# A change to a kernel

A Trainium2 kernel in Tile. Each change is traced through the code before it is run; then its result is given, and at the end why.

## The inputs

From the reference program:

~~~python
D_MODEL = 1024
BATCH = 1
SEQ = 512
DEPTH = 1
RET_HEADS = 4
RET_V_DIM = D_MODEL // 2 // RET_HEADS
RET_QK_DIM = RET_V_DIM // 2
RET_CHUNK = 128
ATT_HEAD_DIM = 64
ATT_HEADS = D_MODEL // 2 // ATT_HEAD_DIM
DILATED_CONFIGS = ((128, 1), (512, 4), (2048, 16))
N_EXPERTS = 16
EC_CAPACITY_FACTOR = 2
D_FF_EXPERT = 2048
RET_QK_W = RET_HEADS * RET_QK_DIM
RET_V_W = RET_HEADS * RET_V_DIM
ATT_W = ATT_HEADS * ATT_HEAD_DIM
MIX_WIDTH = RET_V_W + ATT_W
IN_PROJ_WIDTH = 2 * RET_QK_W + 2 * RET_V_W + 3 * ATT_W
RMS_EPS = 1e-6
GN_EPS = 1e-5
MASK_VALUE = -1e30
kernel_name = "hybrid_retention_dilated_attn_ec_moe"
_drawn_inputs = setup_inputs
def setup_inputs(seed: int = 0) -> dict:
    key = jax.random.key(seed)
    ks = jax.random.split(key, 20)
    f32 = jnp.float32
    D, F, E = D_MODEL, D_FF_EXPERT, N_EXPERTS
    nrm = lambda k, shape, s: jax.random.normal(k, shape, f32) * s
    base_logit = jnp.log(2.0 ** (5.0 + jnp.arange(RET_HEADS, dtype=f32)) - 1.0)
    return {
        "x": nrm(ks[0], (BATCH, SEQ, D), 1.0),
        "c": nrm(ks[1], (BATCH, D), 1.0),
        "w_ada": nrm(ks[2], (DEPTH, D, 6 * D), 0.5 * D ** -0.5),
        "b_ada": nrm(ks[3], (DEPTH, 6 * D), 0.01),
        "g_pre_mix": 1.0 + nrm(ks[4], (DEPTH, D), 0.01),
        "g_post_mix": 1.0 + nrm(ks[5], (DEPTH, D), 0.01),
        "g_pre_ffn": 1.0 + nrm(ks[6], (DEPTH, D), 0.01),
        "g_post_ffn": 1.0 + nrm(ks[7], (DEPTH, D), 0.01),
        "w_in": nrm(ks[8], (DEPTH, D, IN_PROJ_WIDTH), D ** -0.5),
        "ret_decay_fwd": base_logit[None] + nrm(ks[9], (DEPTH, RET_HEADS), 0.1),
        "ret_decay_bwd": base_logit[None] + nrm(ks[10], (DEPTH, RET_HEADS), 0.1),
        "w_out": nrm(ks[11], (DEPTH, MIX_WIDTH, D), MIX_WIDTH ** -0.5),
        "w_router": nrm(ks[12], (DEPTH, D, E), D ** -0.5),
        "w_gate_e": nrm(ks[13], (DEPTH, E, D, F), D ** -0.5),
        "w_up_e": nrm(ks[14], (DEPTH, E, D, F), D ** -0.5),
        "w_down_e": nrm(ks[15], (DEPTH, E, F, D), F ** -0.5),
    }
def setup_inputs(seed=0):
    import zlib
    import numpy as np
    out = dict(_drawn_inputs(seed))
    spreads = {}
    factors = {'g_pre_mix': 4.082, 'g_post_mix': 3.37, 'g_post_ffn': 8.0}
    for name, (base, spread) in spreads.items():
        noise = np.random.default_rng([zlib.crc32(name.encode()), seed]).standard_normal(out[name].shape)
        drawn = base * np.exp(spread * noise) if base else spread * noise
        out[name] = __import__('jax').numpy.asarray(drawn.astype(out[name].dtype))
    for name, factor in factors.items():
        out[name] = (out[name] * factor).astype(out[name].dtype)
    return out
~~~

## The kernel

This version passes the check below.

~~~python
from contextlib import ExitStack
import numpy as np
import concourse.bass as bass
import concourse.tile as tile
from concourse import mybir
from concourse.masks import make_identity
from concourse._compat import with_exitstack
F32 = mybir.dt.float32
BF16 = mybir.dt.bfloat16
F32R = mybir.dt.float32r
AF = mybir.ActivationFunctionType
ALU = mybir.AluOpType
AX = mybir.AxisListType
P = 128
S = 512
NT = S // P
D = 1024
KC = D // P
AH = 8
DH = 64
E = 16
CAP = 64
RMS_EPS = 1e-6
GN_EPS = 1e-5
XW = 896
BIG = 1e30
C_C, C_B, C_GPM, C_GQM, C_GPF, C_GQF = 0, 8, 56, 64, 72, 80
NCOL = 88
M_SHM, M_SCM, M_GM, M_SHF, M_SCF, M_GF = range(6)
RQ, RK, RV, RG, AQ, AK, AV = 0, 256, 512, 1024, 1536, 2048, 2560
N_A, N_B, N_C = 3, 3, 10
WARM = 18
WARM2 = 60
@with_exitstack
def layer(ctx, tc, x, c, w_ada, b_ada, g_pre_mix, g_post_mix, g_pre_ffn, g_post_ffn,
          w_in, dec_f, dec_b, w_out, w_router, w_gate, w_up, w_down,
          delta_c, abias_c, iota_c, out):
    nc = tc.nc
    PSUM = bass.MemoryType.PSUM
    def pool(stack, name, bufs=1, **kw):
        return stack.enter_context(tc.tile_pool(name=name, bufs=bufs, reuse_waits="tile", **kw))
    x_t = x.rearrange("(t p) d -> p t d", p=P)
    out_t = out.rearrange("(t p) d -> p t d", p=P)
    const = pool(ctx, "const")
    ring_a = pool(ctx, "ring_a", N_A)
    yx_pool = pool(ctx, "yx")
    rows = const.tile([NCOL, P], F32, name="rows")
    nc.sync.dma_start(rows[C_C:C_C + KC], c.rearrange("(k p) -> k p", p=P))
    ident = const.tile([P, P], F32, name="ident")
    make_identity(nc, ident)
    ones = const.tile([P, 2], F32, name="ones")
    nc.vector.memset(ones, 1.0)
    ones_r = const.tile([P, 2], F32R, name="ones_r")
    nc.vector.tensor_copy(ones_r, ones)
    mhalf = const.tile([P, 1], F32, name="mhalf")
    nc.vector.memset(mhalf, -0.5)
    iota = const.tile([P, CAP], F32, name="iota")
    nc.scalar.dma_start(iota, iota_c.partition_broadcast(P))
    wr = const.tile([P, KC, E], F32, name="wr")
    nc.scalar.dma_start(wr, w_router.rearrange("(k p) e -> p k e", p=P))
    col = const.tile([P, NCOL], F32, name="col")
    sc = const.tile([P, KC], F32, name="sc")
    mod = const.tile([P, 48], F32, name="mod")
    yx = yx_pool.tile([P, 4096], F32, name="yx")
    yT = yx.rearrange("p (k s) -> p k s", k=KC)
    x1 = yx.rearrange("p (t d) -> p t d", t=NT)
    def rsqrt(pl, ss, n, eps, name, width=1):
        v = pl.tile([P, width], F32, name=name + "v")
        nc.vector.tensor_scalar(v, ss, 1.0 / n, eps, ALU.mult, ALU.add)
        r = pl.tile([P, width], F32, name=name)
        nc.gpsimd.tensor_tensor(r, v, mhalf[:, 0:1].to_broadcast([P, width]), ALU.pow)
        return r
    def rows_of(dst, o, bank):
        for n in range(2):
            b = bank()
            for j in range(4):
                cj = o + 4 * n + j
                nc.tensor.matmul(b[:, P * j:P * j + P], lhsT=mod[:, cj:cj + 1].to_broadcast([P, P]), rhs=ident, start=True, stop=True)
            nc.scalar.copy(dst[:, 512 * n:512 * n + 512], b)
    def mm3(o, l, r, start, stop):
        nc.tensor.matmul(o, lhsT=l[0], rhs=r[0], start=start, stop=False)
        nc.tensor.matmul(o, lhsT=l[0], rhs=r[1], start=False, stop=False)
        nc.tensor.matmul(o, lhsT=l[1], rhs=r[0], start=False, stop=stop)
    def split(hi, lo, src):
        nc.scalar.copy(hi, src)
        nc.vector.tensor_tensor(lo, src, hi, ALU.subtract)
    cp, cm, cr = ExitStack(), ExitStack(), ExitStack()
    w512 = pool(cm, "w512", 6)
    sm = pool(cm, "sm", 4)
    hpool = pool(cr, "hpool", side="right")
    wsp = pool(cr, "wsp", 3, side="right")
    hhi = hpool.tile([P, KC, S], F32R, name="hhi")
    hlo = hpool.tile([P, KC, S], F32R, name="hlo")
    xpool = ExitStack()
    pa = pool(xpool, "pa", side="right")
    xT = pa.tile([P, KC, S], F32, name="xT")
    ce = ExitStack()
    px = pool(ce, "px", side="right")
    ca = ExitStack()
    pb = pool(ca, "pb")
    ring_x = pool(ca, "ring_x", 7)
    selm = pb.tile([P, 2], F32, name="selm")
    nc.gpsimd.memset(selm, 0.0)
    for m in range(2):
        nc.gpsimd.memset(selm[64 * m:64 * m + 1, m:m + 1], 1.0)
        nc.gpsimd.memset(selm[64 * m + 32:64 * m + 33, m:m + 1], 1.0)
    BLOCKS = ((0, 1), (1, 1), (2, 2), (4, 2), (6, 2))
    slots = {}
    def load_block(i):
        k0, nk = BLOCKS[i]
        n = P * nk
        ws = []
        for m in range(2):
            w = ring_x.tile([P, KC, n], F32, name="w")
            c0 = 1024 * m + P * k0
            nc.sync.dma_start(w, w_ada[:, c0:c0 + n].rearrange("(k p) n -> p k n", p=P))
            ws.append(w)
        w = ring_x.tile([P, nk, 768], F32, name="w")
        rws = slice(P * k0, P * (k0 + nk))
        for o, a, n in ((0, AV, 512), (512, AQ, 128), (640, AK, 128)):
            nc.sync.dma_start(w[:, :, o:o + n], w_in[rws, a:a + n].rearrange("(k p) n -> p k n", p=P))
        slots[i] = (ws, w)
    xs = px.tile([P, NT, D], F32, name="xs")
    for t in range(NT):
        nc.sync.dma_start(xs[:, t], x_t[:, t])
    load_block(0)
    for o, v in ((C_B, b_ada), (C_GPM, g_pre_mix), (C_GQM, g_post_mix), (C_GPF, g_pre_ffn), (C_GQF, g_post_ffn)):
        n = v.shape[0] // P
        nc.scalar.dma_start(rows[o:o + n], v.rearrange("(k p) -> k p", p=P))
    load_block(1)
    psp = pool(cp, "psp", 1, space=PSUM)
    def bank_at(shape=(P, 512)):
        return psp.tile(list(shape), F32, name="at", bufs=4)
    def bank_pj():
        return psp.tile([P, 2, 512], F32, name="pj", bufs=2)
    wm = pb.tile([P, 512], BF16, name="wm")
    nc.vector.memset(wm, 0.0)
    wb = bank_pj()
    for i in range(WARM):
        nc.tensor.matmul(wb[:, i % 2], lhsT=wm[:, :P], rhs=wm, start=True, stop=True)
    ct = bank_at()
    nc.tensor.transpose(ct[:, :NCOL], rows, ident[:NCOL, :NCOL])
    nc.vector.tensor_copy(col, ct[:, :NCOL])
    nc.scalar.activation(sc, col[:, C_C:C_C + KC], AF.Silu)
    ss = px.tile([P, NT], F32, name="ss")
    for t in range(NT):
        junk = px.tile([P, D], BF16, name="junk", bufs=2)
        nc.scalar.activation(junk, xs[:, t], AF.Square, accum_out=ss[:, t:t + 1])
        r = rsqrt(px, ss[:, t:t + 1], D, RMS_EPS, f"r0{t}")
        nc.vector.tensor_scalar(xs[:, t], xs[:, t], r, None, ALU.mult)
    def x_chunk(k):
        tp = bank_at()
        for t in range(NT):
            nc.tensor.transpose(tp[:, P * t:P * t + P], xs[:, t, P * k:P * k + P], ident)
        if k % 2:
            nc.vector.tensor_copy(xT[:, k], tp)
        else:
            nc.scalar.copy(xT[:, k], tp)
    def mod_mm(i):
        k0, nk = BLOCKS[i]
        n = P * nk
        ws = slots[i][0]
        for k in range(KC):
            for m in range(2):
                o = 64 * m + 32 * (k % 2)
                nc.tensor.matmul(ada[o:o + 1, :n], lhsT=sc[:, k:k + 1], rhs=ws[m][:, k], start=(k < 2), stop=(k >= 6), tile_position=(0, o))
        ev = pb.tile([P, 256], F32, name="ev", bufs=2)
        nc.scalar.copy(ev[:, :n], ada[:, :n])
        return ev
    def mod_cols(i, ev):
        k0, nk = BLOCKS[i]
        mc = bank_at()
        for q in range(nk):
            nc.tensor.matmul(mc[:, 2 * q:2 * q + 2], lhsT=ev[:, P * q:P * q + P], rhs=selm, start=True, stop=True)
        j = slice(k0, k0 + nk)
        j8 = slice(8 + k0, 8 + k0 + nk)
        nc.vector.tensor_tensor(mod[:, j], mc[:, 0:2 * nk:2], col[:, C_B + k0:C_B + k0 + nk], ALU.add)
        nc.vector.tensor_tensor(mod[:, j8], mc[:, 1:2 * nk:2], col[:, C_B + 8 + k0:C_B + 8 + k0 + nk], ALU.add)
        nc.vector.scalar_tensor_tensor(mod[:, j8], mod[:, j8], 1.0, col[:, C_GPM + k0:C_GPM + k0 + nk], ALU.add, ALU.mult)
    def h_chunk(k):
        h = w512.tile([P, S], F32, name="w5")
        nc.scalar.activation(hhi[:, k], xT[:, k], AF.Identity, bias=mod[:, k:k + 1], scale=mod[:, 8 + k:9 + k])
        nc.vector.tensor_scalar(h, xT[:, k], mod[:, 8 + k:9 + k], mod[:, k:k + 1], ALU.mult, ALU.add)
        nc.vector.tensor_tensor(hlo[:, k], h, hhi[:, k], ALU.subtract)
    def wsplit(raw, shape):
        hi = wsp.tile([P] + shape, F32R, name="hi")
        lo = wsp.tile([P] + shape, F32R, name="lo")
        split(hi, lo, raw)
        return hi, lo
    def hparts(k, f=slice(0, S)):
        return hhi[:, k, f], hlo[:, k, f]
    x_chunk(0)
    x_chunk(1)
    x_chunk(2)
    ada = bank_at()
    nc.vector.memset(ada, 0.0)
    mod_cols(0, mod_mm(0))
    pj = [bank_pj(), bank_pj()]
    av_banks = [pj[0][:, 0], pj[0][:, 1], pj[1][:, 0], pj[1][:, 1]]
    qk_banks = [bank_at(), bank_at()]
    ev = mod_mm(1)
    for i, (k0, nk) in enumerate(BLOCKS):
        for q in range(nk):
            k = k0 + q
            h_chunk(k)
            w = slots[i][1]
            wn = wsplit(w[:, q, 0:512], [512])
            hi = pb.tile([P, 256], F32R, name="hi2", bufs=2)
            lo = pb.tile([P, 256], F32R, name="lo2", bufs=2)
            split(hi, lo, w[:, q, 512:768])
            if q == nk - 1 and i + 1 < len(BLOCKS):
                mod_cols(i + 1, ev)
            for t in range(NT):
                mm3(av_banks[t], hparts(k, slice(P * t, P * t + P)), wn, k == 0, k == KC - 1)
            for j, b in enumerate(qk_banks):
                f = slice(P * j, P * j + P)
                mm3(b, (hi[:, f], lo[:, f]), hparts(k), k == 0, k == KC - 1)
            if k + 3 < KC:
                x_chunk(k + 3)
                if k + 3 == KC - 1:
                    ce.close()
        if i + 2 < len(BLOCKS):
            load_block(i + 2)
            ev = mod_mm(i + 2)
    ca.close()
    xpool.close()
    def ada_block(j, n=512):
        acc = sm.tile([P, n], F32, name="acc", bufs=1)
        for i in range(2):
            w = ring_a.tile([P, 4, n], F32, name="w")
            nc.sync.dma_start(w, w_ada[512 * i:512 * i + 512, P * j:P * j + n].rearrange("(k p) n -> p k n", p=P))
            for k in range(4):
                if i == 0 and k == 0:
                    nc.vector.tensor_scalar(acc, w[:, 0], sc[:, 0:1], None, ALU.mult)
                else:
                    nc.vector.scalar_tensor_tensor(acc, w[:, k], sc[:, 4 * i + k:4 * i + k + 1], acc, ALU.mult, ALU.add)
                yield 1
        ah = w512.tile([P, n], F32R, name="ah", tag="w5")
        al = w512.tile([P, n], F32R, name="al", tag="w5")
        split(ah, al, acc)
        yield 1
        b = bank_at()
        m = n // P
        for i in range(m):
            f = slice(P * i, P * i + P)
            nc.tensor.matmul(b[:, 2 * i:2 * i + 2], lhsT=ah[:, f], rhs=ones_r, start=True, stop=False)
            nc.tensor.matmul(b[:, 2 * i:2 * i + 2], lhsT=al[:, f], rhs=ones_r, start=False, stop=True)
        nc.vector.tensor_tensor(mod[:, j:j + m], b[:, 0:2 * m:2], col[:, C_B + j:C_B + j + m], ALU.add)
    late = pool(cm, "late")
    tabs = pool(cm, "tabs", 3)
    rg = late.tile([P, NT, 512], F32, name="rg")
    rv = late.tile([P, NT, 512], F32, name="rv")
    delta = late.tile([P, XW], F32, name="delta")
    z = late.tile([P, 64], F32, name="z")
    cq = ExitStack()
    qk = pool(cq, "qk", 2, side="right")
    pts = pool(cq, "pts", 2, side="right")
    av = pts.tile([P, NT, 512], F32, name="av", bufs=1)
    def qk_evac(pl, bq, bk, scale, name):
        qs = pl.tile([P, 2, S], F32R, name="qs" + name)
        kh = pl.tile([P, 2, S], F32R, name="kh" + name)
        kl = pl.tile([P, 2, S], F32R, name="kl" + name)
        for e in range(2):
            u = slice(DH * e, DH * e + DH)
            v = slice(DH * (1 - e), DH * (1 - e) + DH)
            nc.gpsimd.memset(kl[v, e].bitcast(F32), 0.0)
            nc.scalar.activation(qs[u, e], bq[u], AF.Copy, scale=scale)
            nc.vector.scalar_tensor_tensor(qs[v, e], bq[u], scale, qs[u, e], ALU.mult, ALU.subtract)
            nc.scalar.copy(kh[u, e], bk[u])
            nc.vector.tensor_tensor(kl[u, e], bk[u], kh[u, e], ALU.subtract)
            nc.scalar.copy(kh[v, e], bk[u])
        return qs, kh, kl
    def load_cols(cols):
        w = ring_a.tile([P, KC, 256], F32, name="w")
        o = 0
        for (a, n) in cols:
            nc.sync.dma_start(w[:, :, o:o + n], w_in[:, a:a + n].rearrange("(k p) n -> p k n", p=P))
            o += n
        return w
    def proj_pair(q0, k0, done):
        w = load_cols([(q0, P), (k0, P)])
        b = bank_pj()
        for kk in range(0, KC, 2):
            hi, lo = wsplit(w[:, kk:kk + 2], [2, 256])
            for i in range(2):
                k = kk + i
                for j in range(2):
                    f = slice(P * j, P * j + P)
                    mm3(b[:, j], (hi[:, i, f], lo[:, i, f]), hparts(k), k == 0, k == KC - 1)
                yield 1.28
        done(b[:, 0], b[:, 1])
        yield 0
    def proj_half(c0, done):
        w = load_cols([(c0, 256)])
        b = bank_pj().rearrange("p a (b n) -> p (a b) n", n=256)
        for kk in range(0, KC, 2):
            hi, lo = wsplit(w[:, kk:kk + 2], [2, 256])
            for i in range(2):
                k = kk + i
                for t in range(NT):
                    mm3(b[:, t], hparts(k, slice(P * t, P * t + P)), (hi[:, i], lo[:, i]), k == 0 and t % 2 == 0, k == KC - 1 and t % 2 == 1)
                yield 1.28
        done(b)
        yield 0
    ready = {}
    def attention():
        def scores(hp, e, a, st):
            h = 2 * hp + e
            qs, kh, kl = ready[hp]
            if a == 0:
                st["bias"] = tabs.tile([P, XW], F32, name="tab")
                nc.sync.dma_start(st["bias"], abias_c[h])
                if e == 0:
                    for n in ("den", "rden", "mm"):
                        st[n] = sm.tile([P, 8], F32, name=n)
            i = 4 * e + a
            f = slice(P * a, P * a + P)
            sp = bank_at()
            nc.tensor.matmul(sp, lhsT=qs[:, e, f], rhs=kh[:, e], start=True, stop=False)
            nc.tensor.matmul(sp, lhsT=qs[:, e, f], rhs=kl[:, e], start=False, stop=True)
            mm, den, rden = st["mm"], st["den"], st["rden"]
            t = w512.tile([P, 512], F32, name="w5")
            nc.vector.tensor_tensor_reduce(t, sp, st["bias"][:, 384 - P * a:896 - P * a], 1.0, 3e38, ALU.add, ALU.min, mm[:, i:i + 1])
            p = w512.tile([P, 512], F32, name="w5")
            nc.scalar.activation(p, t, AF.Exp, bias=mm[:, i:i + 1], scale=-1.0, accum_out=den[:, i:i + 1])
            nc.vector.reciprocal(rden[:, i:i + 1], den[:, i:i + 1])
            nc.gpsimd.tensor_scalar(p, p, rden[:, i:i + 1], 1.0, ALU.mult, ALU.mult)
            return p
        def turn(hp, e, a, p):
            if a == 0:
                PT[hp, e] = pts.tile([P, NT, S], F32, name="pT")
            f = slice(P * a, P * a + P)
            tp = bank_at((P, NT, P))
            for j in range(NT):
                nc.tensor.transpose(tp[:, j], p[:, P * j:P * j + P], ident)
            if a == 0:
                nc.vector.tensor_copy(PT[hp, e][:, :, f], tp)
            else:
                nc.scalar.copy(PT[hp, e][:, :, f], tp)
        def values(hp):
            o = bank_at()
            for j in range(NT):
                for e in range(2):
                    h = 2 * hp + e
                    nc.tensor.matmul(o[DH * e:DH * e + DH], lhsT=av[:, j, DH * h:DH * h + DH], rhs=PT[hp, e][:, j],
                                     start=(j == 0), stop=(j == NT - 1), tile_position=(0, DH * e))
            nc.vector.tensor_copy(yT[:, 4 + hp], o)
        st, queue, PT, pend = {}, [], {}, None
        for hp in range(4):
            while hp not in ready:
                yield None
            for e in range(2):
                for a in range(NT):
                    if pend is not None:
                        values(pend)
                        pend = None
                        yield 1.8
                    if len(queue) >= 2:
                        d = queue.pop(0)
                        turn(*d)
                        if d[1:3] == (1, 3):
                            pend = d[0]
                    queue.append((hp, e, a, scores(hp, e, a, st)))
                    yield 0.86
        while queue:
            turn(*queue.pop(0))
            yield 0.43
        yield 0.5
        values(3)
        yield 1.8
    zz = [z[:, 8 * i:8 * i + 8] for i in range(8)]
    nlg, lg = zz[5], zz[6]
    def decays():
        nc.sync.dma_start(delta, delta_c)
        nc.sync.dma_start(zz[0][:, 0:4], dec_f.partition_broadcast(P))
        nc.sync.dma_start(zz[0][:, 4:8], dec_b.partition_broadcast(P))
        nc.vector.tensor_scalar(zz[4], zz[0], -1.0, None, ALU.mult)
        nc.vector.tensor_tensor(zz[1], zz[0], zz[4], ALU.min)
        nc.scalar.activation(zz[1], zz[1], AF.Exp)
        nc.vector.tensor_scalar(zz[2], zz[1], 2.0, None, ALU.add)
        nc.vector.reciprocal(zz[2], zz[2])
        nc.vector.tensor_tensor(zz[1], zz[1], zz[2], ALU.mult)
        nc.vector.tensor_tensor(zz[2], zz[1], zz[1], ALU.mult)
        nc.vector.memset(zz[3], 2.0 / 19.0)
        for m in range(8, -1, -1):
            nc.vector.tensor_tensor(zz[3], zz[3], zz[2], ALU.mult)
            nc.vector.tensor_scalar(zz[3], zz[3], 2.0 / (2 * m + 1), None, ALU.add)
        nc.vector.tensor_tensor(zz[3], zz[3], zz[1], ALU.mult)
        nc.vector.tensor_scalar(zz[4], zz[4], 0.0, None, ALU.max)
        nc.vector.tensor_tensor(nlg, zz[4], zz[3], ALU.add)
        nc.vector.tensor_scalar(lg, nlg, -1.0, None, ALU.mult)
    def retention():
        pend = []
        def fin(h, yn):
            nc.vector.tensor_tensor(yn, yn, rg[:, :, P * h:P * h + P], ALU.mult)
            tp = bank_at()
            for t in range(NT):
                nc.tensor.transpose(tp[:, P * t:P * t + P], yn[:, t], ident)
            nc.scalar.copy(yT[:, h], tp)
        for h in range(4):
            while "r%d" % (h // 2) not in ready or "rv%d" % (h // 2) not in ready:
                yield None
            e = h % 2
            qs, kh, kl = ready["r%d" % (h // 2)]
            v = tabs.tile([P, XW], F32, name="tab")
            nc.vector.tensor_scalar(v, delta, 0.0, None, ALU.min)
            u = tabs.tile([P, XW], F32, name="tab")
            nc.vector.tensor_scalar(u, delta, 0.0, lg[:, h:h + 1], ALU.max, ALU.mult)
            nc.vector.scalar_tensor_tensor(u, v, nlg[:, 4 + h:5 + h], u, ALU.mult, ALU.add)
            nc.scalar.activation(u, u, AF.Exp)
            As = []
            for a in range(NT):
                f = slice(P * a, P * a + P)
                sp = bank_at()
                nc.tensor.matmul(sp, lhsT=kh[:, e, f], rhs=qs[:, e], start=True, stop=False)
                nc.tensor.matmul(sp, lhsT=kl[:, e, f], rhs=qs[:, e], start=False, stop=True)
                A = w512.tile([P, 512], F32, name="w5")
                nc.vector.tensor_tensor(A, sp, u[:, 384 - P * a:896 - P * a], ALU.mult)
                As.append(A)
                yield 0.43
            if pend and "rg%d" % (pend[0][0] // 2) in ready:
                fin(*pend.pop(0))
                yield 0.43
            y = bank_at((P, NT, P))
            for t in range(NT):
                for a in range(NT):
                    nc.tensor.matmul(y[:, t], lhsT=As[a][:, P * t:P * t + P], rhs=rv[:, a, P * h:P * h + P], start=(a == 0), stop=(a == NT - 1))
                yield 0.87
            st = sm.tile([P, NT, 6], F32, name="st")
            mv = sm.tile([P, NT, 2], F32, name="mv")
            for t in range(NT):
                nc.vector.bn_stats(st[:, t], y[:, t])
            for t in range(NT):
                nc.vector.bn_aggr(mv[:, t], st[:, t])
            rs = sm.tile([P, NT], F32, name="rs")
            nc.vector.tensor_scalar(mv[:, :, 1], mv[:, :, 1], GN_EPS, None, ALU.add)
            nc.gpsimd.tensor_tensor(rs, mv[:, :, 1], mhalf[:, 0:1].to_broadcast([P, NT]), ALU.pow)
            yn = late.tile([P, NT, P], F32, name="yn", bufs=1)
            for t in range(NT):
                nc.vector.tensor_scalar(yn[:, t], y[:, t], mv[:, t, 0:1], rs[:, t:t + 1], ALU.subtract, ALU.mult)
            pend.append((h, yn))
        while pend:
            while "rg%d" % (pend[0][0] // 2) not in ready:
                yield None
            yield 0.5
            fin(*pend.pop(0))
            yield 0.5
    def chain(*gens):
        for g in gens:
            yield from g
    def weave(main, *sides):
        debt = [0.0] * len(sides)
        for dt in main:
            for i, (g, rate) in enumerate(sides):
                debt[i] += (dt or 0) * rate
                while debt[i] > 0:
                    v = next(g, "end")
                    if v == "end":
                        debt[i] = -1e9
                    elif v is None:
                        debt[i] = min(debt[i], 0.0)
                        break
                    else:
                        debt[i] -= v
    def flush(g):
        for _ in g:
            pass
    def set_ready(name, v=True):
        ready[name] = v
    set_ready(0, qk_evac(qk, qk_banks[0], qk_banks[1], -0.125, ""))
    for t in range(NT):
        if t % 2:
            nc.vector.tensor_copy(av[:, t], av_banks[t])
        else:
            nc.scalar.copy(av[:, t], av_banks[t])
    def att_pair(hp):
        return proj_pair(AQ + P * hp, AK + P * hp, lambda q, k: set_ready(hp, qk_evac(qk, q, k, -0.125, "")))
    def ret_pair(r):
        return proj_pair(RQ + P * r, RK + P * r, lambda q, k: set_ready("r%d" % r, qk_evac(late, q, k, 0.125, "r%d" % r)))
    def rv_half(i):
        def done(b):
            nc.scalar.copy(rv[:, :, 256 * i:256 * i + 256], b)
            set_ready("rv%d" % i)
        return proj_half(RV + 256 * i, done)
    def rg_half(i):
        def done(b):
            nc.scalar.activation(rg[:, :, 256 * i:256 * i + 256], b, AF.Silu)
            set_ready("rg%d" % i)
        return proj_half(RG + 256 * i, done)
    att = attention()
    adas = chain(*[ada_block(j) for j in range(16, 48, 4)])
    weave(chain(att_pair(1), ret_pair(0), att_pair(2), rv_half(0), att_pair(3), ret_pair(1), rv_half(1)), (att, 0.6), (adas, 0.9))
    decays()
    ret = retention()
    weave(chain(rg_half(0), rg_half(1)), (att, 0.6), (ret, 0.5), (adas, 0.9))
    flush(att)
    flush(adas)
    cq.close()
    cw = ExitStack()
    pwa = pool(cw, "pwa", side="right")
    wo = {}
    def wo_split(pl, i):
        w = ring_a.tile([P, 2, D], F32, name="w")
        nc.sync.dma_start(w, w_out[256 * i:256 * i + 256].rearrange("(k p) n -> p k n", p=P))
        for j in range(2):
            hi = pl.tile([P, D], F32R, name=f"wohi{2 * i + j}")
            lo = pl.tile([P, D], F32R, name=f"wolo{2 * i + j}")
            split(hi, lo, w[:, j])
            wo[2 * i + j] = (hi, lo)
    KS = [4, 5, 6, 7, 0, 1, 2, 3]
    mix = {}
    def mixed(t, k):
        if t not in mix:
            mix[t] = bank_pj()
        f = slice(P * t, P * t + P)
        for n in range(2):
            g = slice(512 * n, 512 * n + 512)
            mm3(mix[t][:, n], hparts(k, f), (wo[k][0][:, g], wo[k][1][:, g]), k == KS[0], k == KS[-1])
    for i in (2, 3):
        wo_split(pwa, i)
    for k in (4, 5, 6, 7):
        split(hhi[:, k], hlo[:, k], yT[:, k])
    def first_part():
        for t in range(2):
            for k in (4, 5, 6, 7):
                mixed(t, k)
                yield 1.28
    weave(first_part(), (ret, 1.7))
    flush(ret)
    cm.close()
    mp = pool(ctx, "mp")
    ring_b = pool(ctx, "ring_b", N_B)
    pos = mp.tile([P, NT, E], F32, name="pos")
    aff = mp.tile([P, NT, E], F32, name="aff")
    rst2 = mp.tile([P, NT], F32, name="rst2")
    SHc, GSc = mod[:, 24:32], mod[:, 32:40]
    po = pool(cw, "po")
    pw = pool(cw, "pw", 2)
    for i in (0, 1):
        wo_split(po, i)
    for k in range(4):
        split(hhi[:, k], hlo[:, k], yT[:, k])
    nc.vector.tensor_tensor(mod[:, 16:24], mod[:, 16:24], col[:, C_GQM:C_GQM + 8], ALU.mult)
    nc.vector.scalar_tensor_tensor(mod[:, 32:40], mod[:, 32:40], 1.0, col[:, C_GPF:C_GPF + 8], ALU.add, ALU.mult)
    nc.vector.tensor_tensor(mod[:, 40:48], mod[:, 40:48], col[:, C_GQF:C_GQF + 8], ALU.mult)
    GM = po.tile([P, D], F32, name="GM")
    shw = po.tile([P, E], F32, name="shw")
    wrs = po.tile([P, KC, E], F32, name="wrs")
    def constants():
        rows_of(GM, 16, bank_at)
        b = bank_at()
        for k in range(KC):
            nc.tensor.matmul(b[:, :E], lhsT=SHc[:, k:k + 1].to_broadcast([P, P]), rhs=wr[:, k], start=(k == 0), stop=(k == KC - 1))
        nc.vector.tensor_copy(shw, b[:, :E])
        nc.vector.tensor_tensor(wrs, wr, GSc.rearrange("p (k o) -> p k o", o=1).to_broadcast([P, KC, E]), ALU.mult)
    affT = po.tile([E, S], F32, name="affT")
    xrs = {}
    def residual(t):
        xr = xrs[t]
        bk = mix[t].rearrange("p a b -> p (a b)")
        s1 = pw.tile([P, 2], F32, name="s1")
        junk = pw.tile([P, D], BF16, name="junk", bufs=1)
        nc.scalar.activation(junk, bk, AF.Square, accum_out=s1[:, 0:1])
        r = rsqrt(pw, s1[:, 0:1], D, RMS_EPS, "r1")
        for n in range(2):
            g = slice(512 * n, 512 * n + 512)
            nc.vector.scalar_tensor_tensor(x1[:, t, g], bk[:, g], r, GM[:, g], ALU.mult, ALU.mult)
            nc.vector.tensor_tensor(x1[:, t, g], x1[:, t, g], xr[:, g], ALU.add)
        junk = pw.tile([P, D], BF16, name="junk", bufs=1)
        nc.scalar.activation(junk, x1[:, t], AF.Square, accum_out=s1[:, 1:2])
        v = pw.tile([P, 1], F32, name="r2v")
        nc.vector.tensor_scalar(v, s1[:, 1:2], 1.0 / D, RMS_EPS, ALU.mult, ALU.add)
        nc.gpsimd.tensor_tensor(rst2[:, t:t + 1], v, mhalf, ALU.pow)
    def route(t):
        f = slice(P * t, P * t + P)
        x1T = pw.tile([P, KC, P], F32, name="x1T")
        for n in range(2):
            tp = bank_at((P, NT, P))
            for j in range(4):
                nc.tensor.transpose(tp[:, j], x1[:, t, 512 * n + P * j:512 * n + P * j + P], ident)
            if n:
                nc.vector.tensor_copy(x1T[:, 4:8], tp)
            else:
                nc.scalar.copy(x1T[:, 0:4], tp)
        lp = bank_at()
        for k in range(KC):
            nc.tensor.matmul(lp[:, :E], lhsT=x1T[:, k], rhs=wrs[:, k], start=(k == 0), stop=(k == KC - 1))
        lgt = pw.tile([P, E], F32, name="lgt")
        nc.vector.scalar_tensor_tensor(lgt, lp[:, :E], rst2[:, t:t + 1], shw, ALU.mult, ALU.add)
        mx = pw.tile([P, 3], F32, name="mx")
        nc.vector.tensor_reduce(mx[:, 0:1], lgt, axis=AX.X, op=ALU.max, negate=True)
        nc.scalar.activation(aff[:, t], lgt, AF.Exp, bias=mx[:, 0:1], accum_out=mx[:, 1:2])
        nc.vector.reciprocal(mx[:, 2:3], mx[:, 1:2])
        nc.vector.tensor_scalar(aff[:, t], aff[:, t], mx[:, 2:3], None, ALU.mult)
        tp = bank_at()
        nc.tensor.transpose(tp[:E, :P], aff[:, t], ident)
        nc.vector.tensor_copy(affT[:, f], tp[:E, :P])
    for t in range(NT):
        xrs[t] = pw.tile([P, D], F32, name="xr")
        nc.gpsimd.dma_start(xrs[t], x_t[:, t])
        if t < 2:
            if t == 0:
                for k in (0, 1, 2):
                    mixed(0, k)
                    mixed(1, k)
                mixed(0, 3)
                constants()
                residual(0)
                mixed(1, 3)
            else:
                residual(1)
        else:
            for k in KS:
                mixed(t, k)
                if k == 5:
                    route(t - 2)
            residual(t)
    route(2)
    route(3)
    work = po.tile([E, S], F32, name="work")
    m8 = po.tile([E, 8], F32, name="m8")
    src = affT
    for r in range(CAP // 8):
        nc.vector.max(m8, src)
        nc.vector.match_replace(work, m8, src, -1.0)
        src = work
    mask = affT
    nc.vector.tensor_scalar(mask, work, 0.0, None, ALU.is_lt)
    cum = work
    nc.vector.tensor_tensor_scan(cum, mask, mask, 0.0, ALU.add, ALU.bypass)
    nc.vector.tensor_tensor(cum, cum, mask, ALU.mult)
    tp = bank_at()
    for t in range(NT):
        nc.tensor.transpose(tp[:, E * t:E * t + E], cum[:, P * t:P * t + P], ident[:E, :E])
    nc.vector.tensor_copy(pos, tp[:, :NT * E].rearrange("p (t e) -> p t e", t=NT))
    wb = bank_pj()
    for i in range(WARM2):
        nc.tensor.matmul(wb[:, i % 2, :P], lhsT=x1[:, NT - 1, 0:P], rhs=x1[:, NT - 1, D - P:D], start=True, stop=True)
    cw.close()
    cr.close()
    cp.close()
    ring_c = pool(ctx, "ring_c", N_C, side="right")
    mw = pool(ctx, "mw", 1, side="right")
    psg = pool(ctx, "psg", 1, space=PSUM)
    pst = pool(ctx, "pst", 2, space=PSUM)
    GFr = mw.tile([P, D], F32, name="GFr")
    rows_of(GFr, 40, lambda: pst.tile([P, 512], F32, name="tb"))
    once = tc.alloc_tile_pool(name="once", bufs=2, side="right", reuse_waits="tile")
    state = {"n": 0, "acc": None}
    order = [ring_a] * N_A + [ring_b] * N_B + [ring_c] * N_C
    def wtile(shape, src):
        i = state["n"]
        state["n"] += 1
        first = len(order)
        if first <= i < first + 2:
            t = once.tile(shape, F32, name="w")
        else:
            t = order[(i if i < first else i - 2) % first].tile(shape, F32, name="w")
        nc.sync.dma_start(t, src)
        return t
    def selection(pr, es, dst, val):
        for i, e in enumerate(es):
            for t in range(NT):
                nc.vector.tensor_scalar(dst[:, t, i], iota, pos[:, t, e:e + 1], val(t, e), ALU.is_equal, ALU.mult)
    def scatter_sel(es, name):
        selg = mw.tile([P, NT, 2, CAP], F32, name="selg")
        selection(pr, es, selg, lambda t, e: aff[:, t, e:e + 1])
        sT = mw.tile([P, S], F32, name=name)
        tp = pst.tile([P, 512], F32, name="tb")
        for t in range(NT):
            nc.tensor.transpose(tp[:, P * t:P * t + P], selg[:, t].rearrange("p e c -> p (e c)"), ident)
        nc.scalar.copy(sT, tp)
        return sT
    def scatter(lhsT, rhs, n, first):
        f = slice(512 * n, 512 * n + 512)
        acc = state["acc"]
        for t in range(NT):
            sb = psg.tile([P, 512], F32, name="sb")
            nc.tensor.matmul(sb, lhsT=lhsT[:, P * t:P * t + P], rhs=rhs, start=True, stop=True)
            if first:
                nc.vector.tensor_copy(acc[:, t, f], sb)
            else:
                nc.vector.tensor_tensor(acc[:, t, f], acc[:, t, f], sb, ALU.add)
    for pr in range(E // 2):
        last = pr == E // 2 - 1
        sel = mw.tile([P, NT, 2, CAP], F32, name="sel")
        selection(pr, (2 * pr, 2 * pr + 1), sel, lambda t, e: rst2[:, t:t + 1])
        xeT = mw.tile([P, KC, P], F32, name="xeT", bufs=2)
        for i in range(2):
            tp = pst.tile([P, 4, P], F32, name="tb")
            for j in range(4):
                k = 4 * i + j
                for t in range(NT):
                    nc.tensor.matmul(tp[:, j], lhsT=x1[:, t, P * k:P * k + P],
                                     rhs=sel[:, t].rearrange("p e c -> p (e c)"), start=(t == 0), stop=(t == NT - 1))
            for j in range(4):
                k = 4 * i + j
                if j % 2:
                    nc.scalar.activation(xeT[:, k], tp[:, j], AF.Identity, bias=SHc[:, k:k + 1], scale=GSc[:, k:k + 1])
                else:
                    nc.vector.tensor_scalar(xeT[:, k], tp[:, j], GSc[:, k:k + 1], SHc[:, k:k + 1], ALU.mult, ALU.add)
        selT = scatter_sel((2 * pr, 2 * pr + 1), "selT")
        if last:
            selT2 = scatter_sel((E - 1, E - 1), "selT2")
        ypair = mw.tile([P, D], F32, name="ypair")
        for e in range(2):
            ex = 2 * pr + e
            gu = [[psg.tile([P, 512], F32, name=f"gu{m}{i}") for i in range(2)] for m in range(2)]
            for k in range(KC):
                for m, wsrc in enumerate((w_gate, w_up)):
                    w = wtile([P, 2048], wsrc[ex, P * k:P * k + P])
                    for i in range(2):
                        for g in range(2):
                            f = 1024 * i + 512 * g
                            nc.tensor.matmul(gu[m][i][64 * g:64 * g + 64], lhsT=xeT[:, k, 64 * e:64 * e + 64], rhs=w[:, f:f + 512],
                                             start=(k == 0), stop=(k == KC - 1), tile_position=(0, 64 * g))
            heT = mw.tile([P, 2, 4, 2, CAP], F32, name="heT")
            for i in range(2):
                sg = mw.tile([P, 512], F32, name="sg")
                nc.scalar.activation(sg, gu[0][i], AF.Silu)
                hh = mw.tile([P, 512], F32, name="hh")
                nc.vector.tensor_tensor(hh, gu[1][i], sg, ALU.mult)
                tp = pst.tile([P, 4, P], F32, name="tb")
                for q in range(4):
                    nc.tensor.transpose(tp[:, q], hh[:, P * q:P * q + P], ident)
                nc.scalar.copy(heT[:, i].rearrange("p q g c -> p q (g c)"), tp)
            def hchunk(fc):
                return heT[:, fc // 8, fc % 4, (fc // 4) % 2]
            if last and e == 1:
                for n in range(2):
                    yb = psg.tile([P, 512], F32, name="yb")
                    for j in range(4):
                        w = wtile([P, 4, 512], w_down[ex, 512 * j:512 * j + 512, 512 * n:512 * n + 512].rearrange("(k p) n -> p k n", p=P))
                        for k in range(4):
                            fc = 4 * j + k
                            g = k % 2
                            nc.tensor.matmul(yb[64 * g:64 * g + 64], lhsT=hchunk(fc), rhs=w[:, k],
                                             start=(fc < 2), stop=(fc >= 14), tile_position=(0, 64 * g))
                    yl = mw.tile([P, 512], F32, name="yl", bufs=2)
                    nc.scalar.copy(yl, yb)
                    scatter(selT2, yl, n, False)
            else:
                yb = psg.tile([P, 512], F32, name="yb")
                for j in range(8):
                    w = wtile([P, 2, D], w_down[ex, 256 * j:256 * j + 256].rearrange("(k p) n -> p k n", p=P))
                    for k in range(2):
                        fc = 2 * j + k
                        for n in range(2):
                            nc.tensor.matmul(yb[64 * n:64 * n + 64], lhsT=hchunk(fc), rhs=w[:, k, 512 * n:512 * n + 512],
                                             start=(fc == 0), stop=(fc == 15), tile_position=(0, 64 * n))
                nc.vector.tensor_copy(ypair[64 * e:64 * e + 64, 0:512], yb[0:64])
                nc.scalar.copy(ypair[64 * e:64 * e + 64, 512:1024], yb[64:128])
                if state["acc"] is None and e == 1:
                    once.release()
                    accp = pool(ctx, "accp", side="right")
                    state["acc"] = accp.tile([P, NT, D], F32, name="acc")
                if last:
                    for n in range(2):
                        scatter(selT[0:64], ypair[0:64, 512 * n:512 * n + 512], n, False)
        if not last:
            for n in range(2):
                scatter(selT, ypair[:, 512 * n:512 * n + 512], n, pr == 0)
    acc = state["acc"]
    sf = mw.tile([P, NT, 3], F32, name="sf")
    for t in range(NT):
        for n in range(2):
            f = slice(512 * n, 512 * n + 512)
            junk = mw.tile([P, 512], F32, name="sg")
            nc.scalar.activation(junk, acc[:, t, f], AF.Square, accum_out=sf[:, t, n:n + 1])
        nc.vector.tensor_tensor(sf[:, t, 2:3], sf[:, t, 0:1], sf[:, t, 1:2], ALU.add)
        r = rsqrt(mw, sf[:, t, 2:3], D, RMS_EPS, "rf")
        nc.gpsimd.tensor_tensor(acc[:, t], acc[:, t], GFr, ALU.mult)
        nc.vector.scalar_tensor_tensor(acc[:, t], acc[:, t], r, x1[:, t], ALU.mult, ALU.add)
        nc.sync.dma_start(out_t[:, t], acc[:, t])
def _tables():
    p = np.arange(P)[:, None]
    xx = np.arange(XW)[None, :]
    d = xx - 384 - p
    a = np.abs(d)
    n = (a <= 64).astype(np.int64) + ((a % 4 == 0) & (a <= 256)) + (a % 16 == 0)
    bias = [np.where(n > 0, a * 2.0 ** -(h + 1) - np.log(np.maximum(n, 1)), BIG).astype(np.float32) for h in range(AH)]
    return d.astype(np.float32), np.stack(bias), np.arange(1, CAP + 1, dtype=np.float32)
_INS = ["x", "c", "w_ada", "b_ada", "g_pre_mix", "g_post_mix", "g_pre_ffn", "g_post_ffn", "w_in",
        "ret_decay_fwd", "ret_decay_bwd", "w_out", "w_router", "w_gate_e", "w_up_e", "w_down_e"]
def kernel(**inputs):
    import concourse.bacc as bacc
    from concourse.bass_utils import run_bass_kernel_spmd
    nc = bacc.Bacc("TRN2", target_bir_lowering=False, num_devices=1)
    arrays, args = {}, []
    for name in _INS:
        a = np.ascontiguousarray(inputs[name])[0]
        arrays["in_" + name] = np.ascontiguousarray(a)
        args.append(nc.dram_tensor("in_" + name, a.shape, mybir.dt.from_np(a.dtype), kind="ExternalInput").ap())
    for name, a in zip(("delta", "abias", "iota"), _tables()):
        arrays["tab_" + name] = a
        args.append(nc.dram_tensor("tab_" + name, a.shape, F32, kind="ExternalInput").ap())
    args.append(nc.dram_tensor("out", (S, D), F32, kind="ExternalOutput").ap())
    with tile.TileContext(nc) as tc:
        layer(tc, *args)
    r = run_bass_kernel_spmd(nc, [arrays], core_ids=[0])
    return r.results[0]["out"][None]
~~~

## The check

Each version is built for the chip and then run in the instruction-level simulator with its race detector on. The run must end, and the outputs must be finite and agree with the reference within bounds. A version can fail by a data race, a semaphore race, a deadlock, NaN or inf, wrong values, a read of memory that it has not written, or a refusal by the build. The simulator fills memory that was never written with NaN and refuses most reads of bytes that still belong to an earlier tile. Tile gives a tile its slot at its first write; tiles of one tag take their slots in the order in which the code first writes them, while other ready work may be reordered; a deadlock over slots is found when the kernel is built.

## Change 1, to the kernel above

~~~diff
--- before.py
+++ after.py
@@ -28,7 +28,7 @@
 NCOL = 88
 M_SHM, M_SCM, M_GM, M_SHF, M_SCF, M_GF = range(6)
 RQ, RK, RV, RG, AQ, AK, AV = 0, 256, 512, 1024, 1536, 2048, 2560
-N_A, N_B, N_C = 3, 3, 10
+N_A, N_B, N_C = 2, 5, 9
 WARM = 18
 WARM2 = 60
 @with_exitstack
@@ -44,8 +44,6 @@
     const = pool(ctx, "const")
     ring_a = pool(ctx, "ring_a", N_A)
     yx_pool = pool(ctx, "yx")
-    rows = const.tile([NCOL, P], F32, name="rows")
-    nc.sync.dma_start(rows[C_C:C_C + KC], c.rearrange("(k p) -> k p", p=P))
     ident = const.tile([P, P], F32, name="ident")
     make_identity(nc, ident)
     ones = const.tile([P, 2], F32, name="ones")
@@ -84,13 +82,13 @@
     def split(hi, lo, src):
         nc.scalar.copy(hi, src)
         nc.vector.tensor_tensor(lo, src, hi, ALU.subtract)
-    cp, cm, cr = ExitStack(), ExitStack(), ExitStack()
-    w512 = pool(cm, "w512", 6)
+    cp, cm, cr, cq = ExitStack(), ExitStack(), ExitStack(), ExitStack()
+    w512 = pool(cm, "w512", 5)
     sm = pool(cm, "sm", 4)
     hpool = pool(cr, "hpool", side="right")
-    wsp = pool(cr, "wsp", 3, side="right")
     hhi = hpool.tile([P, KC, S], F32R, name="hhi")
     hlo = hpool.tile([P, KC, S], F32R, name="hlo")
+    wsp = pool(cq, "wsp", 2, side="right")
     xpool = ExitStack()
     pa = pool(xpool, "pa", side="right")
     xT = pa.tile([P, KC, S], F32, name="xT")
@@ -120,6 +118,8 @@
         for o, a, n in ((0, AV, 512), (512, AQ, 128), (640, AK, 128)):
             nc.sync.dma_start(w[:, :, o:o + n], w_in[rws, a:a + n].rearrange("(k p) n -> p k n", p=P))
         slots[i] = (ws, w)
+    rows = px.tile([NCOL, P], F32, name="rows")
+    nc.sync.dma_start(rows[C_C:C_C + KC], c.rearrange("(k p) -> k p", p=P))
     xs = px.tile([P, NT, D], F32, name="xs")
     for t in range(NT):
         nc.sync.dma_start(xs[:, t], x_t[:, t])
@@ -226,14 +226,14 @@
     xpool.close()
     def ada_block(j, n=512):
         acc = sm.tile([P, n], F32, name="acc", bufs=1)
-        for i in range(2):
-            w = ring_a.tile([P, 4, n], F32, name="w")
-            nc.sync.dma_start(w, w_ada[512 * i:512 * i + 512, P * j:P * j + n].rearrange("(k p) n -> p k n", p=P))
-            for k in range(4):
+        for i in range(4):
+            w = late.tile([P, 2, n], F32, name="wa", bufs=2)
+            nc.sync.dma_start(w, w_ada[256 * i:256 * i + 256, P * j:P * j + n].rearrange("(k p) n -> p k n", p=P))
+            for k in range(2):
                 if i == 0 and k == 0:
                     nc.vector.tensor_scalar(acc, w[:, 0], sc[:, 0:1], None, ALU.mult)
                 else:
-                    nc.vector.scalar_tensor_tensor(acc, w[:, k], sc[:, 4 * i + k:4 * i + k + 1], acc, ALU.mult, ALU.add)
+                    nc.vector.scalar_tensor_tensor(acc, w[:, k], sc[:, 2 * i + k:2 * i + k + 1], acc, ALU.mult, ALU.add)
                 yield 1
         ah = w512.tile([P, n], F32R, name="ah", tag="w5")
         al = w512.tile([P, n], F32R, name="al", tag="w5")
@@ -250,24 +250,21 @@
     tabs = pool(cm, "tabs", 3)
     rg = late.tile([P, NT, 512], F32, name="rg")
     rv = late.tile([P, NT, 512], F32, name="rv")
-    delta = late.tile([P, XW], F32, name="delta")
     z = late.tile([P, 64], F32, name="z")
-    cq = ExitStack()
     qk = pool(cq, "qk", 2, side="right")
     pts = pool(cq, "pts", 2, side="right")
     av = pts.tile([P, NT, 512], F32, name="av", bufs=1)
     def qk_evac(pl, bq, bk, scale, name):
         qs = pl.tile([P, 2, S], F32R, name="qs" + name)
         kh = pl.tile([P, 2, S], F32R, name="kh" + name)
-        kl = pl.tile([P, 2, S], F32R, name="kl" + name)
+        kl = pl.tile([P, S], F32R, name="kl" + name)
         for e in range(2):
             u = slice(DH * e, DH * e + DH)
             v = slice(DH * (1 - e), DH * (1 - e) + DH)
-            nc.gpsimd.memset(kl[v, e].bitcast(F32), 0.0)
             nc.scalar.activation(qs[u, e], bq[u], AF.Copy, scale=scale)
             nc.vector.scalar_tensor_tensor(qs[v, e], bq[u], scale, qs[u, e], ALU.mult, ALU.subtract)
             nc.scalar.copy(kh[u, e], bk[u])
-            nc.vector.tensor_tensor(kl[u, e], bk[u], kh[u, e], ALU.subtract)
+            nc.vector.tensor_tensor(kl[u], bk[u], kh[u, e], ALU.subtract)
             nc.scalar.copy(kh[v, e], bk[u])
         return qs, kh, kl
     def load_cols(cols):
@@ -317,11 +314,12 @@
             f = slice(P * a, P * a + P)
             sp = bank_at()
             nc.tensor.matmul(sp, lhsT=qs[:, e, f], rhs=kh[:, e], start=True, stop=False)
-            nc.tensor.matmul(sp, lhsT=qs[:, e, f], rhs=kl[:, e], start=False, stop=True)
+            u = slice(DH * e, DH * e + DH)
+            nc.tensor.matmul(sp, lhsT=qs[u, e, f], rhs=kl[u], start=False, stop=True)
             mm, den, rden = st["mm"], st["den"], st["rden"]
             t = w512.tile([P, 512], F32, name="w5")
             nc.vector.tensor_tensor_reduce(t, sp, st["bias"][:, 384 - P * a:896 - P * a], 1.0, 3e38, ALU.add, ALU.min, mm[:, i:i + 1])
-            p = w512.tile([P, 512], F32, name="w5")
+            p = t
             nc.scalar.activation(p, t, AF.Exp, bias=mm[:, i:i + 1], scale=-1.0, accum_out=den[:, i:i + 1])
             nc.vector.reciprocal(rden[:, i:i + 1], den[:, i:i + 1])
             nc.gpsimd.tensor_scalar(p, p, rden[:, i:i + 1], 1.0, ALU.mult, ALU.mult)
@@ -345,6 +343,7 @@
                     nc.tensor.matmul(o[DH * e:DH * e + DH], lhsT=av[:, j, DH * h:DH * h + DH], rhs=PT[hp, e][:, j],
                                      start=(j == 0), stop=(j == NT - 1), tile_position=(0, DH * e))
             nc.vector.tensor_copy(yT[:, 4 + hp], o)
+            set_ready("y%d" % (4 + hp))
         st, queue, PT, pend = {}, [], {}, None
         for hp in range(4):
             while hp not in ready:
@@ -371,7 +370,6 @@
     zz = [z[:, 8 * i:8 * i + 8] for i in range(8)]
     nlg, lg = zz[5], zz[6]
     def decays():
-        nc.sync.dma_start(delta, delta_c)
         nc.sync.dma_start(zz[0][:, 0:4], dec_f.partition_broadcast(P))
         nc.sync.dma_start(zz[0][:, 4:8], dec_b.partition_broadcast(P))
         nc.vector.tensor_scalar(zz[4], zz[0], -1.0, None, ALU.mult)
@@ -392,20 +390,22 @@
     def retention():
         pend = []
         def fin(h, yn):
-            nc.vector.tensor_tensor(yn, yn, rg[:, :, P * h:P * h + P], ALU.mult)
             tp = bank_at()
             for t in range(NT):
                 nc.tensor.transpose(tp[:, P * t:P * t + P], yn[:, t], ident)
-            nc.scalar.copy(yT[:, h], tp)
+            nc.vector.tensor_tensor(yT[:, h], tp, rg[:, h], ALU.mult)
+            set_ready("y%d" % h)
         for h in range(4):
             while "r%d" % (h // 2) not in ready or "rv%d" % (h // 2) not in ready:
                 yield None
             e = h % 2
+            w = slice(DH * e, DH * e + DH)
             qs, kh, kl = ready["r%d" % (h // 2)]
             v = tabs.tile([P, XW], F32, name="tab")
-            nc.vector.tensor_scalar(v, delta, 0.0, None, ALU.min)
+            nc.sync.dma_start(v, delta_c)
             u = tabs.tile([P, XW], F32, name="tab")
-            nc.vector.tensor_scalar(u, delta, 0.0, lg[:, h:h + 1], ALU.max, ALU.mult)
+            nc.vector.tensor_scalar(u, v, 0.0, lg[:, h:h + 1], ALU.max, ALU.mult)
+            nc.vector.tensor_scalar(v, v, 0.0, None, ALU.min)
             nc.vector.scalar_tensor_tensor(u, v, nlg[:, 4 + h:5 + h], u, ALU.mult, ALU.add)
             nc.scalar.activation(u, u, AF.Exp)
             As = []
@@ -413,8 +413,8 @@
                 f = slice(P * a, P * a + P)
                 sp = bank_at()
                 nc.tensor.matmul(sp, lhsT=kh[:, e, f], rhs=qs[:, e], start=True, stop=False)
-                nc.tensor.matmul(sp, lhsT=kl[:, e, f], rhs=qs[:, e], start=False, stop=True)
-                A = w512.tile([P, 512], F32, name="w5")
+                nc.tensor.matmul(sp, lhsT=kl[w, f], rhs=qs[w, e], start=False, stop=True)
+                A = late.tile([P, 512], F32, name="A", bufs=4)
                 nc.vector.tensor_tensor(A, sp, u[:, 384 - P * a:896 - P * a], ALU.mult)
                 As.append(A)
                 yield 0.43
@@ -482,17 +482,19 @@
             nc.scalar.copy(rv[:, :, 256 * i:256 * i + 256], b)
             set_ready("rv%d" % i)
         return proj_half(RV + 256 * i, done)
-    def rg_half(i):
-        def done(b):
-            nc.scalar.activation(rg[:, :, 256 * i:256 * i + 256], b, AF.Silu)
+    def rg_pair(i):
+        def done(b0, b1):
+            nc.scalar.activation(rg[:, 2 * i], b0, AF.Silu)
+            nc.scalar.activation(rg[:, 2 * i + 1], b1, AF.Silu)
             set_ready("rg%d" % i)
-        return proj_half(RG + 256 * i, done)
+        return proj_pair(RG + 256 * i, RG + 256 * i + P, done)
     att = attention()
     adas = chain(*[ada_block(j) for j in range(16, 48, 4)])
-    weave(chain(att_pair(1), ret_pair(0), att_pair(2), rv_half(0), att_pair(3), ret_pair(1), rv_half(1)), (att, 0.6), (adas, 0.9))
+    ret = retention()
+    weave(att_pair(1), (att, 0.6), (adas, 0.8))
     decays()
-    ret = retention()
-    weave(chain(rg_half(0), rg_half(1)), (att, 0.6), (ret, 0.5), (adas, 0.9))
+    weave(chain(ret_pair(0), rv_half(0), att_pair(2), rv_half(1), att_pair(3), ret_pair(1)), (att, 0.5), (ret, 0.2), (adas, 0.8))
+    weave(chain(rg_pair(0), rg_pair(1)), (att, 0.5), (ret, 0.45), (adas, 0.8))
     flush(att)
     flush(adas)
     cq.close()
@@ -516,16 +518,22 @@
         for n in range(2):
             g = slice(512 * n, 512 * n + 512)
             mm3(mix[t][:, n], hparts(k, f), (wo[k][0][:, g], wo[k][1][:, g]), k == KS[0], k == KS[-1])
-    for i in (2, 3):
+    for i in (2, 3, 0, 1):
         wo_split(pwa, i)
-    for k in (4, 5, 6, 7):
-        split(hhi[:, k], hlo[:, k], yT[:, k])
+    parts_of_y = set()
+    def need_y(k):
+        if k not in parts_of_y:
+            while "y%d" % k not in ready:
+                next(ret)
+            split(hhi[:, k], hlo[:, k], yT[:, k])
+            parts_of_y.add(k)
     def first_part():
         for t in range(2):
-            for k in (4, 5, 6, 7):
+            for k in KS[:6]:
+                need_y(k)
                 mixed(t, k)
                 yield 1.28
-    weave(first_part(), (ret, 1.7))
+    weave(first_part(), (ret, 1.0))
     flush(ret)
     cm.close()
     mp = pool(ctx, "mp")
@@ -536,10 +544,8 @@
     SHc, GSc = mod[:, 24:32], mod[:, 32:40]
     po = pool(cw, "po")
     pw = pool(cw, "pw", 2)
-    for i in (0, 1):
-        wo_split(po, i)
-    for k in range(4):
-        split(hhi[:, k], hlo[:, k], yT[:, k])
+    for k in KS:
+        need_y(k)
     nc.vector.tensor_tensor(mod[:, 16:24], mod[:, 16:24], col[:, C_GQM:C_GQM + 8], ALU.mult)
     nc.vector.scalar_tensor_tensor(mod[:, 32:40], mod[:, 32:40], 1.0, col[:, C_GPF:C_GPF + 8], ALU.add, ALU.mult)
     nc.vector.tensor_tensor(mod[:, 40:48], mod[:, 40:48], col[:, C_GQF:C_GQF + 8], ALU.mult)
@@ -564,8 +570,10 @@
         r = rsqrt(pw, s1[:, 0:1], D, RMS_EPS, "r1")
         for n in range(2):
             g = slice(512 * n, 512 * n + 512)
-            nc.vector.scalar_tensor_tensor(x1[:, t, g], bk[:, g], r, GM[:, g], ALU.mult, ALU.mult)
-            nc.vector.tensor_tensor(x1[:, t, g], x1[:, t, g], xr[:, g], ALU.add)
+            nc.vector.tensor_tensor(x1[:, t, g], bk[:, g], GM[:, g], ALU.mult)
+        for n in range(2):
+            g = slice(512 * n, 512 * n + 512)
+            nc.vector.scalar_tensor_tensor(x1[:, t, g], x1[:, t, g], r, xr[:, g], ALU.mult, ALU.add)
         junk = pw.tile([P, D], BF16, name="junk", bufs=1)
         nc.scalar.activation(junk, x1[:, t], AF.Square, accum_out=s1[:, 1:2])
         v = pw.tile([P, 1], F32, name="r2v")
@@ -600,13 +608,12 @@
         nc.gpsimd.dma_start(xrs[t], x_t[:, t])
         if t < 2:
             if t == 0:
-                for k in (0, 1, 2):
+                constants()
+                for k in KS[6:]:
                     mixed(0, k)
+                residual(0)
+                for k in KS[6:]:
                     mixed(1, k)
-                mixed(0, 3)
-                constants()
-                residual(0)
-                mixed(1, 3)
             else:
                 residual(1)
         else:
~~~

### Trace

1. The hunks, in order.
- `N_A, N_B, N_C = 2, 5, 9`: ring depths; `order` stays 16 long.
- `rows` moves from `const` to `px`.
- `w512` 6→5; `wsp` 3→2, now on stack `cq`.
- `ada_block`: four loads into `late` tag "wa", bufs=2.
- `delta` removed; `kl` is [P, S] without memset; the second score matmul uses `qs[u, e, f]`, `kl[u]`; `p = t`.
- `set_ready("y..")` flags; `fin` gates after the transpose; `v` loaded from `delta_c`; `A` in `late`, bufs=4.
- `rg_pair` through `proj_pair`; new weaves.
- All four `wo_split` into `pwa`; `need_y`; `first_part` over `KS[:6]`.
- `residual` arithmetic and the t=0 order.

2. `rows`. It is written by the `c` DMA and five scalar DMAs (88 rows) and read once by `transpose(ct...)`, long before `ce.close()`. Right-side order: `hpool`, `wsp`, `pa`, `px`, then `qk`, `pts` after `pa` and `px` close; `cq.close()` unwinds pts, qk, wsp; `pwa` opens above `hpool`. Nested correctly.

3. `kl`. For e=0, `kl[0:64]` is written; for e=1, `kl[64:128]`. Readers take `kl[u]` or `kl[w, f]`, both written. Both operands start at partition 64e, so the row position agrees. The old product had zeros in `kl[v, e]`, so only hi·lo over rows u counted: same sum.
Bank question: the K=128 matmul and the K=64 matmul write the same `sp`. The Trainium skill, "PSUM — Partial Sum Buffer", measures the collision for different row tiles of one tiling mode writing one bank. Here the first matmul spans all 128 rows, so its row groups include those of the second; these are not disjoint row tiles. Consecutive K=64 matmuls each have their own `bank_at()` tile. A small residual risk remains.

4. In-place operations. `activation(p, t, Exp)` with p = t has full overlap, element for element. `u` is computed from `v` before `v` is clamped by `min`, so u = max(δ,0)·lg + min(δ,0)·nlg, as before. Both are VectorE instructions ordered by tile dependences.

5. Gate layout. `proj_pair` yields `b[:, j]` = [128 features, 512 tokens]; `rg[:, 2i]` takes columns RG+256i, `rg[:, 2i+1]` RG+256i+128, so `rg[:, h]` is head h transposed. `tp` has the same layout; one PSUM input, one SBUF input. `rv_half(0)` covers heads 0 and 1. `ada_block`: row 256i+128k+p pairs with `sc[:, 2i+k]`. `residual`: (bk·GM)·r + xr, unchanged.

6. `decays()` follows the first weave, which has no `ret` side; `lg` and `nlg` are written before retention's first step.

7. Tag "yn" has `bufs=1`. Can yn(1) be written before `fin(0)` is issued? `fin` in the loop is conditional: `if pend and "rg%d" % (pend[0][0] // 2) in ready`, with no wait when the flag is missing. The pace of `ret` decides. Cost per head: 4×0.43, then 4×0.87 = 5.20, plus 0.43 if `fin` runs. The check for head 1 is run by the `next` call after cumulative 5.20+1.72 = 6.92.

8. Second weave, rate 0.2: each main yield adds 0.256 of debt. While `ret` yields None the debt is reset to 0. "rv0" is set in `done`, followed by `yield 0`; debt is 0 there, so no call. Remaining: att_pair(2), rv_half(1), att_pair(3), ret_pair(1) = 32 yields = 8.192 of credit. A call is made whenever spending is below credit. Spending: head 0 reaches 1.72, then 2.59, 3.46, 4.33, 5.20; head 1 scores 5.63, 6.06, 6.49, 6.92. At credit 7.168 (28th yield) 6.92 is below credit, so the call runs the check. "rg0" is set only in the third weave, so `fin(0)` is skipped; y(1) is allocated and t=0 issued, 7.79. Credit 7.936 (31st yield): t=1, 8.66. Credit ends at 8.192; head 1 has two t-steps left.

9. Third weave, debt restarts at 0, 0.576 per yield. Yield 1: t=2, spent 0.87. Yield 2 (1.152): t=3, 1.74. Yield 3 (1.728): no call. Yield 4 (2.304): the call writes yn(1) and appends it; pend = [0, 1]; "r1" and "rv1" are ready, so head 2 starts: A0, 2.17; A1, 2.60. Yield 5 (2.88): A2, 3.03. Yield 6 (3.456): A3, 3.46. Yield 7 (4.032): check for head 2; `rg_pair(0)` calls `done` only after yield 8, so "rg0" is still missing. y(2) is allocated, t=0, 4.33. Yield 8 (4.608): t=1, 5.20. During `rg_pair(1)`: t=2, t=3, yn(2), head 3 scores, then the check passes and `fin(0)` is issued, followed by y(3).

10. So yn(1) and yn(2) are written in code before `fin(0)` reads yn(0). The slot of yn(0) is released only after the transposes in `fin(0)`. Out-of-order readiness alone could let `fin(0)` run first; it needs `tp = bank_at()`, tag "at", bufs=4, first written in code order. Which "at" tiles ahead of it are stuck?
- y(1): read by the yn(1) writes, which wait for the yn slot. Held until `fin(0)`.
- y(2): read by the yn(2) writes, waiting for `fin(1)`. Held.
- Head 2's and head 3's `sp`: freed after the `A` write; A(2) needs As(1) released by the y(1) matmuls, A(3) needs the y(2) matmuls; both complete without yn.
- Attention and ada tiles free themselves independently of `ret`.
Two slots remain rotating if slots come from a free pool, so `tp` of `fin(0)` can be obtained on that count.

11. Other tags between. `st`, `mv`, `rs` have 4 slots in `sm`: no block. `tabs` (3): v of head 2 is released before its A writes, u after them. "pj": `rg_pair` needs nothing from `ret`. No further cycle there. After `fin(0)`: yn(1) writes, y(1) frees; y(3) takes a slot; then `first_part`. `need_y(4..7)` are ready. The tail loop issues `fin(1)` after yn(3) in code: y(2) and y(3) are held, two slots free, `tp` obtainable; then yn(2), `fin(2)`, yn(3), `fin(3)`. With a scheduler that reorders ready work and draws from the free pool, the chain resolves. The original has the same unguarded check, but its rate 0.5 gives only 5.12 before "rg0", below 6.92, so it never exercised this path.

12. Fixed rotation case. If the fourth "at" tile after y(1) had to take y(1)'s slot, it would block, and `tp` of `fin(0)` behind it: a cycle. The stated rule fixes only first-write order, so step 10 governs; the dependence on reordering VectorE work (yn(1) deferred past later instructions) is the weak point.

13. Space in the `pwa` phase, per partition, left: ring_a 16, yx 16, w512 10, sm ≈2.5, tabs 10.5, const ≈1.5, late = rg 8 + rv 8 + wa 8 + A 8 + yn 2 + 2×10 = 54; sum ≈110.5 KiB. Right: hpool 32 + pwa 64 = 96. Total ≈206.5. In bytes: const 512+32·3+256+512+352+32+192 = 1952; sm 2048 + 4·(32·3+96+32+32) = 3072; late 55296+256; tabs 10752. Left 16384·2+10240+3072+10752+55552+1952 = 114336; right 98304; 212640 against about 212,800. It fits by about 200 bytes. Earlier phase: right 32+8+20+24 = 84, smaller. Expert phase: 16 ring slots of 8 KiB as before, and `rows` is gone.

14. `mix`: two "pj" slots; start on k=4, stop on k=3; `hhi[:, k]` is overwritten after the last projection is issued. `x1[:, 0]` overlays yT chunks 0–1, all split by `need_y` beforehand.

15. Weighing. Values, layouts and space close. The riskiest place is the yn(1) write ahead of `fin(0)` with one slot; it is closed only by `bufs=4` on "at", of which at most two stay held. A build-time slot deadlock is the main alternative, then the margin of about 200 bytes. The forecast is a pass, narrowly.

Verdict before the run: it passes the check (chance of passing: 52 in 100).

### Result

The version passed the check.

## Why change 1 passed

A near version read memory that it had not written, or went out of bounds:

~~~text
RuntimeError: Attempt to read data for sbuf tensor yx_82 (id: 15) accessed memory that's uninitialized
~~~

From that version to this one:

~~~diff
--- before.py
+++ after.py
@@ -344,4 +344,5 @@
                                      start=(j == 0), stop=(j == NT - 1), tile_position=(0, DH * e))
             nc.vector.tensor_copy(yT[:, 4 + hp], o)
+            set_ready("y%d" % (4 + hp))
         st, queue, PT, pend = {}, [], {}, None
         for hp in range(4):
@@ -394,4 +395,5 @@
                 nc.tensor.transpose(tp[:, P * t:P * t + P], yn[:, t], ident)
             nc.vector.tensor_tensor(yT[:, h], tp, rg[:, h], ALU.mult)
+            set_ready("y%d" % h)
         for h in range(4):
             while "r%d" % (h // 2) not in ready or "rv%d" % (h // 2) not in ready:
@@ -519,9 +521,15 @@
     for i in (2, 3, 0, 1):
         wo_split(pwa, i)
-    for k in KS[:6]:
-        split(hhi[:, k], hlo[:, k], yT[:, k])
+    parts_of_y = set()
+    def need_y(k):
+        if k not in parts_of_y:
+            while "y%d" % k not in ready:
+                next(ret)
+            split(hhi[:, k], hlo[:, k], yT[:, k])
+            parts_of_y.add(k)
     def first_part():
         for t in range(2):
             for k in KS[:6]:
+                need_y(k)
                 mixed(t, k)
                 yield 1.28
@@ -537,6 +545,6 @@
     po = pool(cw, "po")
     pw = pool(cw, "pw", 2)
-    for k in KS[6:]:
-        split(hhi[:, k], hlo[:, k], yT[:, k])
+    for k in KS:
+        need_y(k)
     nc.vector.tensor_tensor(mod[:, 16:24], mod[:, 16:24], col[:, C_GQM:C_GQM + 8], ALU.mult)
     nc.vector.scalar_tensor_tensor(mod[:, 32:40], mod[:, 32:40], 1.0, col[:, C_GPF:C_GPF + 8], ALU.add, ALU.mult)
~~~

The rule for reads comes from the check and the message: most reads must follow a write of the same bytes through the same tile; and Tile orders a read only after writes that the code has already issued. The exposed place is `split(hhi[:, k], hlo[:, k], yT[:, k])`, since `yT` is a view of `yx`.

The near version ran it for all of `KS[:6]` (4, 5, 6, 7, 0, 1) before `first_part`. `flush(att)` had written chunks 4 to 7. By hand count (not run), `fin(0)` is issued at the 16th paying yield of the third weave (credit 9.216 against 8.66 spent), and `fin(1)` only in the `while pend` tail. So `yT[:, 1]` is likely the unwritten part of `yx_82`; the message names no chunk.

The passing version calls `need_y(k)` just before `mixed(t, k)`. With 1.28 of credit per yield, `fin(1)` is issued after k=6 (credit 3.84), and `fin(2)` and `fin(3)` after k=7 (5.12). All precede `need_y(1)`, so at these rates `while "y%d" % k not in ready` never loops; with `set_ready("y%d" % h)` it guards other rates.

The original kernel split chunks 0 to 3 after `flush(ret)`. The K=128 and K=64 matmuls into one `sp` bank are not run on a chip.

The trace in hindsight. Steps 10 and 11 decided it; the counts of steps 7 to 9 and the 212640-byte total recount correctly. The risk that the near run exposes was barely traced: step 14 says only "all split by `need_y` beforehand", without placing `fin(1)` against `need_y(1)`.

Step 10, "free themselves independently of `ret`", is false: `st["bias"]` shares tag "tab" with `u` and `v`; no cycle results. Step 13's rounded figures are low: "sm ≈2.5" is 3 KiB by its own 3072 bytes, "const ≈1.5" is 1.9 KiB by its 1952, and the 54 for late leaves out the 256 of its 55296+256, so the sum of ≈110.5 is 111.7 KiB and the total of ≈206.5 is 207.7 KiB. Its sums also omit the phase holding `ring_b`, `po` and `pwa` together. Steps 10 and 12 rested on a guess about slot assignment. The result settles the slot deadlock and the space; step 3's bank doubt stays open for the chip.

To carry over. When a read is moved ahead of the `flush` of a generator that writes its operand, run the interleaving by hand and find, for each chunk, the yield at which its write is issued; the read must come after it in code or behind a ready flag.
